# A change to a kernel

A Trainium2 kernel in raw Bass. Each change is traced through the code before it is run; then its result is given, and at the end why.

## The inputs

From the reference program:

~~~python
D_MODEL = 1024
BATCH = 1
SEQ = 256
DEPTH = 2
N_MIXERS = 2
N_GDN_LAYERS = (DEPTH + 1) // 2
N_SB_LAYERS = DEPTH // 2
GDN_HEAD_DIM = 128
GDN_QK_HEADS = D_MODEL // 128
GDN_V_HEADS = 2 * GDN_QK_HEADS
GDN_KEY_DIM = GDN_QK_HEADS * GDN_HEAD_DIM
GDN_VAL_DIM = GDN_V_HEADS * GDN_HEAD_DIM
GDN_CONV_K = 4
GDN_CONV_DIM = 2 * GDN_KEY_DIM + GDN_VAL_DIM
GDN_IN_DIM = GDN_CONV_DIM + GDN_VAL_DIM + 2 * GDN_V_HEADS
GDN_CHUNK = 64
SB_HEAD_DIM = 128
SB_HEADS = D_MODEL // SB_HEAD_DIM
SB_DIM = SB_HEADS * SB_HEAD_DIM
SB_BLOCK = 128
FF_DIM = 7 * D_MODEL // 2
N_EXPERTS = 8
TOP_K = 2
DEEPNORM_ALPHA = (2.0 * DEPTH) ** 0.25
DEEPNORM_BETA = (8.0 * DEPTH) ** -0.25
LN_EPS = 1e-5
RMS_EPS = 1e-6
kernel_name = 'hybrid_gdn_stickbreak_moe_deepnorm'
~~~

The reference program's inputs, by name, type and shape:

~~~text
x: float32 [1, 256, 1024]
gdn_w_in: float32 [1, 1024, 6176]
gdn_conv_w: float32 [1, 4, 4096]
gdn_a_log: float32 [1, 16]
gdn_dt_bias: float32 [1, 16]
gdn_norm_w: float32 [1, 128]
gdn_w_out: float32 [1, 2048, 1024]
sb_w_in: float32 [1, 1024, 3072]
sb_w_out: float32 [1, 1024, 1024]
ffn_w_gate: float32 [1, 1024, 3584]
ffn_w_up: float32 [1, 1024, 3584]
ffn_w_down: float32 [1, 3584, 1024]
moe_router: float32 [1, 1024, 8]
moe_w_gate: float32 [1, 8, 1024, 3584]
moe_w_up: float32 [1, 8, 1024, 3584]
moe_w_down: float32 [1, 8, 3584, 1024]
ln_g: float32 [2, 2, 1024]
ln_b: float32 [2, 2, 1024]
~~~

## The kernel

This version passes the check below. Parts that the changes do not touch are left out, as marked.

~~~python
from contextlib import ExitStack
import concourse.bass as bass
from concourse import mybir
ALU = mybir.AluOpType
ACT = mybir.ActivationFunctionType
AX_X = mybir.AxisListType.X
F32 = mybir.dt.float32
F32R = mybir.dt.float32r
I32 = mybir.dt.int32
ds = bass.ds
P = 128
SEQ = 256
NT = SEQ // P
D = 1024
KD = D // P
# ... lines 16 to 34 left out
SCALE = float(P) ** -0.5
# ... lines 36 to 41 left out
FFN_UNITS = 6 * FC
# ... lines 43 to 45 left out
U_FFN = U_OUT + OUT_UNITS
U_SBIN = U_FFN + FFN_UNITS
# ... lines 48 to 54 left out
class Stages:
    def __init__(self, sem, names, lead=False):
        self.sem = sem
        self.names = list(names)
        self.lead = len(self.names) if lead else 0
        assert len(set(self.names)) == len(self.names)
    def after(self, name, turn=0):
        return turn * len(self.names) + self.names.index(name) + 1 + self.lead
def hybrid_trunk(nc, x, gdn_w_in, gdn_conv_w, gdn_a_log, gdn_dt_bias, gdn_norm_w, gdn_w_out,
                 sb_w_in, sb_w_out, ffn_w_gate, ffn_w_up, ffn_w_down,
                 moe_router, moe_w_gate, moe_w_up, moe_w_down, ln_g, ln_b, out):
    with ExitStack() as ctx:
        def sb(name, shape, dt=F32, where=ctx):
            return where.enter_context(nc.sbuf_tensor(name, shape, dt))
        def sem(name):
            return ctx.enter_context(nc.semaphore(name))
        raw = sb("raw", [P, RAW, UNIT])
        w_hi = sb("w_hi", [P, SPLIT, UNIT], F32R)
        w_lo = sb("w_lo", [P, SPLIT, UNIT], F32R)
        X = sb("X", [P, NT, D])
        cst = sb("cst", [P, 7 + len(LEVELS), P])
# ... lines 76 to 82 stand in the diff
        rwh = sb("rwh", [P, KD, NE], F32R)
        rwl = sb("rwl", [P, KD, NE], F32R)
        stats = sb("stats", [P, NT, 2, 6])
        mv = sb("mv", [P, NT, 2])
        sdev = sb("sdev", [P, NT, 1])
        rstd = sb("rstd", [P, NT, 1])
        warm = sb("warm", [P, 4, 1])
        ps = ctx.enter_context(nc.psum_tensor("ps", [P, 8, 512], F32))
# ... lines 91 to 122 left out
        def lanes(first, k):
            return [first[:, 0], first[:, 1], spare[:, k, 0], spare[:, k, 1]]
        Ec, ETc, Xc, Dc, DTc, Cc = (lanes(b, k) for k, b in enumerate((E_, ET, XB, DB, DTB, CB)))
# ... lines 126 to 134 left out
        baT = kT[0:32, 0, :]
        gdn.close()
        late = ctx
        lnrow = sb("lnrow", [P, 2, D], F32, late)
        xTh = sb("xTh", [P, KD, SEQ], F32R, late)
# ... lines 140 to 149 stand in the diff
        fd = ExitStack()
        hs0 = sb("hs0", [P, NT, 512], F32, fd)
        hTh0 = sb("hTh0", [P, NT, 4, P], F32R, fd)
        hTl0 = sb("hTl0", [P, NT, 4, P], F32R, fd)
        fd.close()
# ... lines 155 to 182 left out
        unit_used = sem("unit_used")
# ... lines 184 to 189 left out
        A_pe = Stages(sem("A_pe"), ["t1A", "t1B", "t2A", "t2B"])
        A_act = Stages(sem("A_act"), ["preA", "c0A", "preB", "z", "siluA", "c0B", "tokA", "siluB", "tokB"], True)
        A_dve = Stages(sem("A_dve"), [f"{j}{m}{c}" for c in "AB" for j in (2, 1, 0) for m in range(4)])
        S_pe = Stages(sem("S_pe"), ["cw", "baT", "ba", "gc", "gl", "kT0", "kT1", "kT2", "kT3", "qT0", "qT1", "qT2", "qT3"])
        S_act = Stages(sem("S_act"), ["bah", "eb", "ax", "ex", "ea", "ln", "sq", "sd",
                                      "qT0", "qT1", "qT2", "qT3", "eg", "kd"])
        S_dve = Stages(sem("S_dve"), ["bal", "cw", "baT", "ba", "xdt", "b1", "b2", "sp", "g", "sq", "rs", "rq",
                                      "kT0", "kT1", "kT2", "kT3", "beg"])
        S_pool = Stages(sem("S_pool"), ["qn", "kn"])
        inv = LEVELS[1:]
        ln = range(LANES)
        C_pool = Stages(sem("C_pool"), ["G.0", "MB.0", "G.2", "MB.2", "MB.1", "MB.3", "G.1", "G.3"]
                        + [f"C{b}.{c}" for b in LEVELS for c in ln] + ["vb", "zn", "kd.0", "kd.1"])
        C_pe = Stages(sem("C_pe"), [f"{n}.{c}" for n in ("kk", "df", "dT", "T1") for c in ln]
# ... lines 204 to 206 left out
        C_act = Stages(sem("C_act"), ["cq"] + [f"{n}.{c}" for n in ("e", "eT") for c in ln]
                       + [f"{n}{b}.{c}" for b in inv for n in ("x", "d") for c in ln if b < 64 or n != "d"]
                       + [f"{n}.{g}" for n in ("v0s", "Ss", "v1s", "sq1") for g in range(GROUPS)], True)
        C_dve = Stages(sem("C_dve"), ["ck"] + [f"{n}.{c}" for c in ln for n in ("L1", "L")]
# ... lines 211 to 213 left out
                       + [f"{n}.{g}" for n in ("o0", "r1", "r", "sq0", "ss0", "o1a", "o1") for g in range(GROUPS)], True)
        O_pe, O_act, O_dve, O_pool = (Stages(sem(n), s) for n, s in (
            ("O_pe", [f"t{c}" for c in range(8)]),
            ("O_act", ["sd"] + [f"h{c}" for c in range(8)]),
            ("O_dve", ["rs", "g0", "g1", "l0", "g2", "l1", "g3", "l2", "g4", "l3", "g5", "l4", "l5", "l6", "l7"]),
            ("O_pool", ["n", "z"])))
        ln_dve = [Stages(sem(f"ln_dve{k}"), [n for n in ("r0", "sa0", "sb0", "ag0", "r1", "rc0", "g0", "b0",
                                                         "sa1", "sb1", "ag1", "rc1", "g1", "b1") if n[0] != "r" or n[1] == "c" or k < 3])
                  for k in range(4)]
        ln_act = [Stages(sem(f"ln_act{k}"), ["sd0", "sd1"]) for k in range(4)]
        y_done = sem("y_done")
        names = ("t", "s", "hh", "h", "hl")
# ... lines 226 to 234 stand in the diff
                                      "df", "sm", "p1", "p2", "mask", "cm1", "cm2", "comb", "rk1", "rk2",
                                      "cnt", "ov", "z0", "z1", "z2"] + [f"pre{e}" for e in range(1, NE)]
                       + [n + str(q) for q in range(MAX_OVER)
                          for n in ("in", "im", "pr", "sr", "ad", "pg", "sg", "pi", "si")]
                       + ["rt", "gt", "no", "nc", "ni", "xl", "xa"])
        K_pe = Stages(sem("K_pe"), ["hi", "lo", "tr"])
        K_act = Stages(sem("K_act"), ["hi", "gt"])
        K_dve = Stages(sem("K_dve"), ["s0", "s1", "l7", "l0"])
        yh_done, yl_done, scattered, added = sem("yh_done"), sem("yl_done"), sem("scattered"), sem("added")
        def cols(w, half, c0):
            return w[half * 512:(half + 1) * 512, ds(c0, 512)].rearrange("(k p) n -> p k n", p=P)
        def rows(w, r0):
            return w[ds(r0, 256), :].rearrange("(k p) n -> p k n", p=P)
# ... lines 248 to 251 left out
        def units(j, turn=0):
            return j + 6 * turn + 1 + CREDIT
        block = ctx.enter_context(nc.Block())
        @block.sync
        def _(sp):
            def load(j, turn, src, k):
                sp.wait_ge(lo_done, units(j - RAW, turn))
                sp.dma_start(raw[:, j % RAW, :].rearrange("p (k n) -> p k n", k=k), src)\
                  .then_inc(raw_in[j % RAW], 16)
            for t in range(NT):
                sp.dma_start(X[:, t], x[0, t * P:(t + 1) * P, :]).then_inc(x_in[t], 16)
# ... lines 263 to 266 left out
            for u in range(OUT_UNITS):
                if u == 2:
                    sp.wait_ge(C_dve.sem, C_dve.after("o1.1", TURNS - 1))
# ... lines 270 to 296 left out
            sp.wait_ge(R_dve.sem, R_dve.after("ni"))
# ... lines 298 to 304 left out
            for t in range(NT):
                sp.wait_ge(ln_dve[3].sem, ln_dve[3].after(f"b{t}"))
                sp.dma_start(out[0, t * P:(t + 1) * P, :], X[:, t]).then_inc(out_done, 16)
            sp.wait_ge(out_done, 16 * NT)
        @block.gpsimd
        def _(pool):
            nc.gpsimd.memset(IDENT, 0.0).then_inc(cst_step, 1)
# ... lines 312 to 317 left out
            nc.gpsimd.memset(zeros[:].bitcast(F32), 0.0).then_inc(cst_step, 1)
# ... lines 319 to 349 left out
            pool.wait_ge(unit_used, units(A_UNITS - 1))
            with pool.Fori(0, TURNS) as i:
                def triangle(dst, mask, v, c):
                    nc.gpsimd.tensor_tensor(dst[c], mask.unsqueeze(1).broadcast_to([P, HPG, P]),
                                            v[:, c % 2, ds(8 * i + 4 * (c // 2), HPG)].unsqueeze(2)
                                            .broadcast_to([P, HPG, P]), ALU.mult).then_inc(C_pool.sem, 1)
# ... lines 356 to 364 left out
                for b in LEVELS:
                    for c in range(LANES):
# ... lines 367 to 373 left out
                        nc.gpsimd.tensor_tensor(Cc[c], Ec[c], LEVEL[b].unsqueeze(1).broadcast_to([P, HPG, P]),
                                                ALU.mult).then_inc(C_pool.sem, 1)
# ... lines 376 to 398 left out
        def _(act):
# ... lines 400 to 411 left out
            def hi(j, turn=0):
                act.wait_ge(raw_in[j % RAW], 16 * (turn + j // RAW + 1))
                act.wait_ge(unit_used, units(j - SPLIT, turn))
                nc.scalar.activation(unit_hi(j), raw[:, j % RAW, :], ACT.Copy).then_inc(hi_done, 1)
# ... lines 416 to 448 left out
            def by_token(c, i):
                act.wait_ge(A_pe.sem, A_pe.after("t2" + "AB"[c], i))
                nc.scalar.activation(tok[:, ds(i * 8 + 4 * c, 4), :, :],
                                     ps[:, 4 + 2 * c:6 + 2 * c, :].rearrange("p t (m d) -> p m t d", d=P),
                                     ACT.Copy).then_inc(A_act.sem, 1)
            def project(i, first=False):
# ... lines 455 to 467 left out
                act.wait_ge(unit_used, units(1, i))
                nc.scalar.activation(pre[:, 0], ps[:, 0:2, :], ACT.Copy).then_inc(A_act.sem, 1)
                hi(6, i)
                first_tap(0, i)
                act.wait_ge(unit_used, units(3, i))
                nc.scalar.activation(pre[:, 1], ps[:, 2:4, :], ACT.Copy).then_inc(A_act.sem, 1)
                hi(7, i)
                act.wait_ge(unit_used, units(5, i))
                nc.scalar.activation(zs[:, :, ds(i * 512, 512)], ps[:, 0:2, :], ACT.Silu).then_inc(A_act.sem, 1)
            project(0, True)
            act.wait_ge(S_dve.sem, S_dve.after("ba"))
            nc.scalar.activation(beta[:], ba[:, :, 0:VH], ACT.Exp, scale=-1.0).then_inc(S_act.sem, 1)
            act.wait_ge(S_dve.sem, S_dve.after("xdt"))
            nc.scalar.activation(axdt[:], xdt[:], ACT.Abs).then_inc(S_act.sem, 1)
            act.wait_ge(S_act.sem, S_act.after("ax"))
            nc.scalar.activation(axdt[:], axdt[:], ACT.Exp, scale=-1.0).then_inc(S_act.sem, 1)
            nc.scalar.activation(negA[:], negA[:], ACT.Exp).then_inc(S_act.sem, 1)
            act.wait_ge(S_act.sem, S_act.after("ex"))
            nc.scalar.activation(lsp[:], axdt[:], ACT.Ln, bias=1.0).then_inc(S_act.sem, 1)
# ... lines 487 to 496 left out
            nc.scalar.activation(rsn[:], ssq[:], ACT.Sqrt, bias=RMS_EPS).then_inc(S_act.sem, 1)
# ... lines 498 to 503 left out
            for q, bank in enumerate((3, 0, 1, 4)):
                act.wait_ge(S_pe.sem, S_pe.after(f"qT{q}"))
                nc.scalar.activation(tok[:, 2 * q:2 * q + 2].rearrange("p h t d -> p (h t d)"), ps[:, bank, :],
                                     ACT.Copy).then_inc(S_act.sem, 1)
            act.wait_ge(S_pe.sem, S_pe.after("gl"))
            nc.scalar.activation(eg1[:], ps[:, 2, 0:VH], ACT.Exp).then_inc(S_act.sem, 1)
            nc.scalar.activation(kdec[:], ps[:, 2, VH:2 * VH], ACT.Exp).then_inc(S_act.sem, 1)
            act.wait_ge(lo_done, units(A_UNITS - 1))
            act.wait_ge(S_act.sem, S_act.after("qT3"))
            with act.Fori(0, TURNS) as i:
# ... lines 514 to 516 left out
                for n, dst in (("df", Ec), ("dT", ETc)):
                    for c in range(LANES):
                        act.wait_ge(C_pe.sem, C_pe.after(f"{n}.{c}", i))
                        nc.scalar.activation(flat(dst[c]), ps[:, 4 + c, :], ACT.Exp).then_inc(C_act.sem, 1)
                for b in inv:
                    for c in range(LANES):
                        act.wait_ge(C_pe.sem, C_pe.after(f"X{b}.{c}", i))
                        nc.scalar.activation(flat(Xc[c]), ps[:, c, :], ACT.Copy).then_inc(C_act.sem, 1)
                    for c in range(LANES):
                        if b < 64:
                            act.wait_ge(C_pe.sem, C_pe.after(f"T{b}.{c}", i))
                            nc.scalar.activation(flat(Dc[c]), ps[:, 4 + c, :], ACT.Copy).then_inc(C_act.sem, 1)
                for n, dst, bank in (("v0", Xc, 0), ("S", Cc, 1)):
                    for grp in range(GROUPS):
                        act.wait_ge(C_pe.sem, C_pe.after(f"{n}.{grp}", i))
                        nc.scalar.activation(flat(dst[2 * grp]), ps[:, 2 * grp + bank, :], ACT.Copy).then_inc(C_act.sem, 1)
                for grp in range(GROUPS):
                    act.wait_ge(C_pe.sem, C_pe.after(f"v1.{grp}", i))
                    nc.scalar.activation(flat(Xc[2 * grp + 1]), ps[:, 2 * grp + 1, :], ACT.Copy).then_inc(C_act.sem, 1)
                for grp, scratch in enumerate((E_[:, 1], CB[:, 0])):
                    act.wait_ge(C_dve.sem, C_dve.after(f"o1.{grp}", i))
# ... lines 538 to 545 left out
            nc.scalar.activation(rsn[:], ssq[:], ACT.Sqrt, scale=1.0 / P, bias=RMS_EPS).then_inc(O_act.sem, 1)
# ... lines 547 to 556 left out
            def ffn(base, turn, S, done, tiles, g_bank, t_bank, hs, hTh):
                def silu(n, gate):
                    act.wait_ge(unit_used, gate)
                    act.wait_ge(S["t"], n + 1)
                    nc.scalar.activation(hs[:], ps[:, g_bank:g_bank + tiles, :], ACT.Silu).then_inc(S["s"], 1)
                def hidden(n):
                    act.wait_ge(S["t"], n + 2)
                    nc.scalar.activation(hTh[:].rearrange("p t m d -> p t (m d)"), ps[:, t_bank:t_bank + tiles, :],
                                         ACT.Copy).then_inc(S["hh"], 1)
# ... lines 566 to 568 left out
                hi(base + 4, turn)
                hi(base + 5, turn)
                hidden(done)
                with act.Fori(0, FC - 1) as c:
                    hi(base + 6, turn + c)
                    hi(base + 7, turn + c)
                    hi(base + 8, turn + c)
                    silu(done + c + 1, units(base + 5, turn + c))
                    hi(base + 9, turn + c)
                    hi(base + 10, turn + c)
                    hi(base + 11, turn + c)
                    hidden(done + c + 1)
                return turn + FC - 1
            act.wait_ge(ln_dve[0].sem, ln_dve[0].after("b1"))
            load_ln(1)
            end = ffn(U_FFN, 0, dense, 0, NT, 0, 2, hs0, hTh0)
            hi(U_FFN + 6, end)
            hi(U_FFN + 7, end)
# ... lines 587 to 613 stand in the diff
            act.wait_ge(ln_dve[2].sem, ln_dve[2].after("b1"))
            load_ln(3)
            act.wait_ge(R_dve.sem, R_dve.after("df"))
            nc.scalar.activation(rs["ex"][:], rs["df"][:], ACT.Exp).then_inc(R_act.sem, 1)
            nc.scalar.activation(Xh[:], X[:], ACT.Copy).then_inc(R_act.sem, 1)
            def gathered(r):
                act.wait_ge(K_pe.sem, K_pe.after("hi", r))
                nc.scalar.activation(xeh[:].rearrange("p k s -> p (k s)"), ps[:, 5:7, :].rearrange("p b n -> p (b n)"),
                                     ACT.Copy).then_inc(K_act.sem, 1)
            def slots(r):
                act.wait_ge(K_pe.sem, K_pe.after("tr", r))
                nc.scalar.activation(GTr[:], ps[:, 1, 0:SEQ], ACT.Copy).then_inc(K_act.sem, 1)
# ... lines 626 to 629 left out
            with act.Fori(0, n) as r:
# ... lines 631 to 633 left out
                act.wait_ge(unit_used, units(U_MOE + 5, end))
                nc.scalar.activation(Yh[:], ps[:, 2:4, :].rearrange("p b n -> p (b n)"), ACT.Copy).then_inc(yh_done, 1)
# ... lines 636 to 640 left out
        def _(pe):
            pe.sem_inc(unit_used, CREDIT)
# ... lines 643 to 655 left out
            def wide(j, turn, half, banks, xh, xl):
                pe.wait_ge(lo_done, units(j, turn))
                for t, bank in enumerate(banks):
                    last = wide_tile(j, half, bank, t, xh, xl)
                return last.then_inc(unit_used, 1)
            def wide_first(j, k, banks, xh, xl):
                for t, bank in enumerate(banks):
                    for half in range(2):
                        pe.wait_ge(xt_lo, 4 * k + 2 * t + half + 1)
                        if t == 0:
                            pe.wait_ge(lo_done, units(j + half))
                        last = wide_tile(j + half, half, bank, t, xh, xl)
                        if t == NT - 1:
                            last.then_inc(unit_used, 1)
            def deep(j, turn, banks, lhs, start, stop, final=False):
                pe.wait_ge(lo_done, units(j, turn))
# ... lines 672 to 680 left out
                return last.then_inc(unit_used, 1)
# ... lines 682 to 691 left out
            def to_channels(c, i):
                pe.wait_ge(A_act.sem, A_act.after("pre" + "AB"[c], i))
                pe.wait_ge(A_act.sem, A_act.after("tok" + "AB"[c], i - 1))
                for m in range(4):
                    for t in range(NT):
                        o = (m % 2) * SEQ + t * P
                        last = nc.tensor.transpose(ps[:, 4 + 2 * c + m // 2, o:o + P], pre[:, c, t, m * P:(m + 1) * P],
                                                   IDENT)
                last.then_inc(A_pe.sem, 1)
# ... lines 701 to 707 left out
            def project(i, first=False):
# ... lines 709 to 715 left out
                if first:
                    pe.wait_ge(small_in, SMALL)
                    nc.tensor.transpose(ps[:, 5, 0:P], cwr, IDENT).then_inc(S_pe.sem, 1)
# ... lines 719 to 769 left out
            with pe.Fori(0, TURNS) as i:
# ... lines 771 to 780 left out
                pe.wait_ge(C_dve.sem, C_dve.after("o1.1", i - 1))
# ... lines 782 to 821 left out
                for grp in range(GROUPS):
                    c0 = 2 * grp
                    pe.wait_ge(C_dve.sem, C_dve.after(f"u64.{c0}", i))
                    heads(c0, lambda h: DTc[c0][:, h, :], lambda h: tok[:, ds(16 + 8 * i + HPG * grp + h, 1), 0, :]
                          .rearrange("p a d -> p (a d)"))
                for grp in range(GROUPS):
                    c0 = 2 * grp
# ... lines 829 to 833 left out
                for grp in range(GROUPS):
                    c0 = 2 * grp
                    pe.wait_ge(C_dve.sem, C_dve.after(f"u64.{c0 + 1}", i))
# ... lines 837 to 839 left out
                for grp in range(GROUPS):
                    c0 = 2 * grp
                    pe.wait_ge(C_dve.sem, C_dve.after(f"r.{grp}", i))
                    heads(c0 + 1, lambda h: DTc[c0 + 1][:, h, :], lambda h: Cc[c0 + 1][:, h, :])
                for grp in range(GROUPS):
                    c0 = 2 * grp
                    pe.wait_ge(C_act.sem, C_act.after(f"v1s.{grp}", i))
                    heads(c0, lambda h: ETc[c0 + 1][:, h, :], lambda h: Xc[c0 + 1][:, h, :])
            pe.wait_ge(C_dve.sem, C_dve.after("o1.1", TURNS - 1))
# ... lines 849 to 867 left out
            def ffn(base, turn, S, done, xh, xl, hs, hTh, hTl, g_banks, u_banks, t_banks, y_banks, before_last=None):
                tiles = range(len(g_banks))
                def chunk(j, turn, n, down):
                    pe.wait_ge(S["s"], n + 1)
                    if len(tiles) == NT and not down:
                        wide_first(j, 1, g_banks, xh, xl)
                    else:
                        wide(j, turn, 0, g_banks, xh, xl)
                        wide(j + 1, turn, 1, g_banks, xh, xl)
                    pe.wait_ge(S["h"], n + 1)
                    if u_banks == t_banks:
                        pe.wait_ge(S["hl"], n + 1)
                    wide(j + 2, turn, 0, u_banks, xh, xl)
                    wide(j + 3, turn, 1, u_banks, xh, xl)
                    if down:
                        down_units(j + 4, turn, n)
                    pe.wait_ge(S["h"], n + 2)
                    pe.wait_ge(S["hl"], n + 1)
                    for t in tiles:
                        for m in range(4):
                            last = nc.tensor.transpose(ps[:, t_banks[t], m * P:(m + 1) * P], hs[:, t, m * P:(m + 1) * P],
                                                       IDENT)
                    last.then_inc(S["t"], 1)
                def down_units(j, turn, n, final=False):
                    pe.wait_ge(S["hl"], n + 1)
                    for half in range(2):
                        deep(j + half, turn, y_banks,
                             lambda t, k: (hTh[:, t, 2 * half + k, :], hTl[:, t, 2 * half + k, :]), False, False,
# ... lines 896 to 903 stand in the diff
                    before_last()
                down_units(base + 4, turn + FC - 1, done + FC, len(tiles) == NT)
            def normalized(k):
                return lambda t: (ln_dve[k].sem, ln_dve[k].after(f"b{t}"))
            transpose_x(4, normalized(0))
# ... lines 909 to 960 stand in the diff
            transpose_x(4, normalized(2))
            pe.wait_ge(R_dve.sem, R_dve.after("rwl"))
            for t in range(NT):
                pe.wait_ge(xt_lo, 12 + 2 * (t + 1))
                for k in range(KD):
                    last = split3(ps[:, 0, t * NE:(t + 1) * NE], xTh[:, k, t * P:(t + 1) * P], xTl[:, k, t * P:(t + 1) * P],
# ... lines 967 to 970 left out
            nc.tensor.matmul(ps[:, 1, 0:NE], LT, mask[:, 0, :], start=True, stop=True)
            nc.tensor.matmul(ps[:, 1, NE:2 * NE], LT, mask[:, 1, :], start=True, stop=False)
# ... lines 973 to 975 left out
            def gather(r):
                pe.wait_ge(K_dve.sem, K_dve.after("s1", r))
                for part, (src, banks) in enumerate(((Xh, (5, 6)), (Xl, (7, 0)))):
# ... lines 979 to 992 left out
            with pe.Fori(0, n) as r:
                pe.wait_ge(K_act.sem, K_act.after("gt", r))
                pe.wait_ge(K_dve.sem, K_dve.after("l0", r))
# ... lines 996 to 1001 left out
                pe.wait_ge(K_act.sem, K_act.after("hi", r + 1))
# ... lines 1003 to 1011 left out
        def _(dve):
# ... lines 1013 to 1019 left out
            def lo(j, turn=0):
                dve.wait_ge(hi_done, j + 6 * turn + 1)
                V.tensor_tensor(unit_lo(j), raw[:, j % RAW, :], unit_hi(j).bitcast(F32), ALU.subtract).then_inc(lo_done, 1)
# ... lines 1023 to 1028 left out
            def layer_norm(k, y_bank, y_unit, th=None, tl=None, bank=None):
                L, A = ln_dve[k], ln_act[k]
                def residual(t):
                    if y_bank is not None:
                        if t == 0:
                            dve.wait_ge(y_done, k + 1)
                        else:
                            dve.wait_ge(unit_used, units(y_unit))
                        V.scalar_tensor_tensor(out=X[:, t], in0=X[:, t], scalar=ALPHA,
                                               in1=ps[:, y_bank + 2 * t:y_bank + 2 * t + 2, :].rearrange("p b n -> p (b n)"),
                                               op0=ALU.mult, op1=ALU.add).then_inc(L.sem, 1)
# ... lines 1040 to 1046 left out
                def scaled(t):
                    dve.wait_ge(A.sem, A.after(f"sd{t}"))
                    V.reciprocal(rstd[:, t], sdev[:, t]).then_inc(L.sem, 1)
                    V.scalar_tensor_tensor(out=X[:, t], in0=X[:, t], scalar=mv[:, t, 0:1], in1=lnrow[:, 0, :],
                                           op0=ALU.subtract, op1=ALU.mult).then_inc(L.sem, 1)
                    dve.wait_ge(L.sem, L.after(f"g{t}"))
                    V.scalar_tensor_tensor(out=X[:, t], in0=X[:, t], scalar=rstd[:, t], in1=lnrow[:, 1, :],
                                           op0=ALU.mult, op1=ALU.add).then_inc(L.sem, 1)
# ... lines 1055 to 1073 left out
            def convolve(c, i):
                for j in (2, 1, 0):
                    for m in range(4):
# ... lines 1077 to 1079 left out
                        if s == 1:
                            dve.wait_ge(A_act.sem, A_act.after("c0" + "AB"[c], i))
# ... lines 1082 to 1114 left out
            dve.wait_ge(S_dve.sem, S_dve.after("sp"))
            V.scalar_tensor_tensor(out=g[:], in0=xdt[:], scalar=-1.0, in1=negA[:].unsqueeze(1).broadcast_to([P, NT, VH]),
                                   op0=ALU.mult, op1=ALU.mult).then_inc(S_dve.sem, 1)
# ... lines 1118 to 1128 left out
            V.tensor_scalar(rsn[:, 0:QK], rsn[:, 0:QK], SCALE, None, ALU.mult).then_inc(S_dve.sem, 1)
# ... lines 1130 to 1137 left out
            V.tensor_tensor(beg1[:], beta[:, 1, :], eg1[:], ALU.mult).then_inc(S_dve.sem, 1)
            dve.wait_ge(S_dve.sem, S_dve.after("kT3"))
            dve.wait_ge(A_act.sem, A_act.after("tokB", 3))
            with dve.Fori(0, TURNS) as i:
                dve.wait_ge(C_pe.sem, C_pe.after("PK.1", i - 1))
                V.tensor_copy(kTc[:], kT[:, ds(4 * i, 4), :]).then_inc(C_dve.sem, 1)
# ... lines 1144 to 1147 left out
                for c in range(LANES):
                    e4 = Ec[c].rearrange("p (q r) d -> p q r d", r=2)
                    dve.wait_ge(C_act.sem, C_act.after(f"e.{c}", i))
                    V.tensor_tensor(e4, e4, pairs(ps[:, c, 0:2 * P]), ALU.mult).then_inc(C_dve.sem, 1)
                    dve.wait_ge(C_dve.sem, C_dve.after(f"L1.{c}", i))
                    dve.wait_ge(C_pool.sem, C_pool.after(f"MB.{c}", i))
                    V.tensor_tensor(Ec[c], Ec[c], Dc[c], ALU.mult).then_inc(C_dve.sem, 1)
                for c in range(LANES):
                    t4 = ETc[c].rearrange("p (q r) d -> p q r d", r=2)
                    dve.wait_ge(C_act.sem, C_act.after(f"eT.{c}", i))
                    V.tensor_tensor(t4, t4, pairs(ps[:, c, 2 * P:4 * P]), ALU.mult).then_inc(C_dve.sem, 1)
                for c in range(LANES):
                    dve.wait_ge(C_pool.sem, C_pool.after(f"C1.{c}", i))
                    V.tensor_tensor(Dc[c], four(IDENT), Cc[c], ALU.subtract).then_inc(C_dve.sem, 1)
# ... lines 1162 to 1164 left out
                for b in inv:
# ... lines 1166 to 1168 left out
                    if b == 2:
                        for c in range(LANES):
                            dve.wait_ge(C_dve.sem, C_dve.after(f"A1.{c}", i))
                            V.tensor_tensor(ETc[c], ETc[c], four(LE), ALU.mult).then_inc(C_dve.sem, 1)
# ... lines 1173 to 1181 left out
                for grp in range(GROUPS):
                    r = Cc[2 * grp + 1]
                    dve.wait_ge(C_pe.sem, C_pe.after(f"PK.{grp}", i))
                    V.tensor_tensor(r, heads(4 + 2 * grp), per_head(beg1, grp), ALU.mult).then_inc(C_dve.sem, 1)
# ... lines 1186 to 1189 left out
                for grp, scratch in enumerate((E_[:, 0], DTB[:, 0])):
                    dve.wait_ge(C_dve.sem, C_dve.after(f"o0.{grp}", i))
                    V.tensor_tensor(scratch, o(grp, 0), o(grp, 0), ALU.mult).then_inc(C_dve.sem, 1)
                for grp, scratch in enumerate((E_[:, 0], DTB[:, 0])):
                    dve.wait_ge(C_dve.sem, C_dve.after(f"sq0.{grp}", i))
                    V.tensor_reduce(ssq[:, ds(8 * i + HPG * grp, HPG), 0], scratch, AX_X, ALU.add).then_inc(C_dve.sem, 1)
# ... lines 1196 to 1199 left out
                for grp in range(GROUPS):
                    dve.wait_ge(C_pe.sem, C_pe.after(f"AV.{grp}", i))
                    dve.wait_ge(C_dve.sem, C_dve.after(f"o1a.{grp}", i))
                    V.tensor_tensor(o(grp, 1), Cc[2 * grp + 1], heads(2 * grp), ALU.add).then_inc(C_dve.sem, 1)
# ... lines 1204 to 1227 left out
            def ffn(base, turn, S, done, tiles, u_bank, t_bank, hs, hTh, hTl):
                def hidden(n, up):
                    dve.wait_ge(unit_used, up)
                    dve.wait_ge(S["s"], n + 2)
                    V.tensor_tensor(hs[:], hs[:], ps[:, u_bank:u_bank + tiles, :], ALU.mult).then_inc(S["h"], 1)
# ... lines 1233 to 1236 left out
                lo(base + 2, turn)
                lo(base + 3, turn)
                hidden(done, units(base + 3, turn))
                lo(base + 4, turn)
                lo(base + 5, turn)
                hidden_lo(done)
                with dve.Fori(0, FC - 1) as c:
                    for j in (6, 7, 8, 9):
                        lo(base + j, turn + c)
                    hidden(done + c + 1, units(base + 7, turn + c))
                    lo(base + 10, turn + c)
                    lo(base + 11, turn + c)
                    hidden_lo(done + c + 1)
                return turn + FC - 1
            end = ffn(U_FFN, 0, dense, 0, NT, 2, 2, hs0, hTh0, hTl0)
# ... lines 1252 to 1277 stand in the diff
            layer_norm(2, 0, U_SBOUT + SBOUT_UNITS - 1, xTh, xTl, 4)
            def step(name, ins):
                ins.then_inc(R_dve.sem, 1)
                dve.wait_ge(R_dve.sem, R_dve.after(name))
            def experts(v):
                return v.broadcast_to([P, NT, NE])
            idx = iota[:, 0:NE].unsqueeze(1).broadcast_to([P, NT, NE])
            dve.wait_ge(R_pe.sem, R_pe.after("lg"))
            step("lg", V.tensor_copy(rt["lg"][:].rearrange("p t e -> p (t e)"), ps[:, 0, 0:NT * NE]))
            for lg, m, eq, ca, i_, oh, rest in (("lg", "m1", "eq1", "ca", "i1", "oh1", "l2"),
                                                ("l2", "m2", "eq2", "c2", "i2", "oh2", None)):
                step(m, V.tensor_reduce(rs[m][:], rt[lg][:], AX_X, ALU.max))
                step(eq, V.tensor_tensor(rt[eq][:], rt[lg][:], experts(rs[m][:]), ALU.is_ge))
                step(ca, V.scalar_tensor_tensor(out=rt[ca][:], in0=rt[eq][:], scalar=-99.0, in1=idx, op0=ALU.mult,
                                                op1=ALU.add))
                step(i_, V.tensor_reduce(rs[i_][:], rt[ca][:], AX_X, ALU.min))
                step(oh, V.tensor_tensor(rt[oh][:], rt[ca][:], experts(rs[i_][:]), ALU.is_equal))
# ... lines 1295 to 1340 left out
            def select(r):
                for t in range(NT):
                    V.tensor_scalar(G[:, t, :], iota[:], ranks[:, t, ds(r, 1)], None, ALU.is_equal).then_inc(K_dve.sem, 1)
            def gathered(r):
                dve.wait_ge(K_pe.sem, K_pe.after("lo", r))
# ... lines 1346 to 1383 left out
~~~

## The check

Each version is built for the chip and then run in the instruction-level simulator with its race detector on. The run must end, and the outputs must be finite and agree with the reference within bounds. A version can fail by a data race, a semaphore race, a deadlock, NaN or inf, wrong values, a read of memory that it has not written, or a refusal by the build. The simulator fills memory that was never written with NaN and refuses most reads of bytes that still belong to an earlier tile. The race detector takes semaphore waits and drains, with what follows from them, as order. Queue order serves between TensorE's matmuls and transposes, except in the row-tile case below; on another engine it does not order a compute instruction's write after an earlier compute instruction's read, whatever the distance. It also counts as data races, when nothing orders them, two engines on one PSUM bank and 32-partition quadrant, reads included; two matmuls from different row tiles of one tiling mode into one bank and quadrant; and two Pool instructions in which different Q7 cores both read or both write the same 16 partitions, the cores being counted from each operand's start partition. A wait on an engine's compute instruction covers its earlier compute instructions. Most reads of SBUF or PSUM bytes last written under another tensor's name are refused, padding included.

## Change 1, to the kernel above

~~~diff
--- before.py
+++ after.py
@@ -76,7 +76,7 @@
         IDENT, LE, GT, LT, NGE, ONES, NONES = (cst[:, i, :] for i in range(7))
         LEVEL = {b: cst[:, 7 + i, :] for i, b in enumerate(LEVELS)}
         iota = sb("iota", [P, P])
-        zeros = sb("zeros", [P, 512], F32R)
+        zeros = sb("zeros", [P, 256], F32R)
         bah = sb("bah", [P, KD, 32], F32R)
         bal = sb("bal", [P, KD, 32], F32R)
         rw = sb("rw", [P, KD, NE])
@@ -140,10 +140,9 @@
         xTl = sb("xTl", [P, KD, SEQ], F32R, late)
         fs = ExitStack()
         qkv = sb("qkv", [P, NT, 3 * D], F32, fs)
-        qTs = sb("qTs", [P, 4, SEQ], F32, fs)
-        kTs = sb("kTs", [P, 4, SEQ], F32, fs)
-        att = sb("att", [P, 4, 384], F32, fs)
-        spl = sb("spl", [P, 4, 384], F32, fs)
+        qTs = sb("qTs", [P, 2, 4, SEQ], F32, fs)
+        kTs = sb("kTs", [P, 2, 4, SEQ], F32, fs)
+        spl = sb("spl", [P, 2, 4, 384], F32, fs)
         aTh = sb("aTh", [P, SBH, SEQ], F32R, fs)
         aTl = sb("aTl", [P, SBH, SEQ], F32R, fs)
         fs.close()
@@ -226,9 +225,10 @@
         dense = {n: sem("dense_" + n) for n in names}
         moe = {n: sem("moe_" + n) for n in names}
         B_act = Stages(sem("B_act"), ["c0", "c1", "c2"], True)
-        T_pe = Stages(sem("T_pe"), ["q", "k", "z", "R", "o"])
-        T_act = Stages(sem("T_act"), ["q", "a", "e", "l", "p", "oh"])
-        T_dve = Stages(sem("T_dve"), ["k", "sp", "m0", "m1", "mn", "n0", "n1", "ol"])
+        T_pe = Stages(sem("T_pe"), ["qk0", "z0", "qk1", "z1", "R0", "R1", "o0", "o1"])
+        T_act = Stages(sem("T_act"), ["q0", "a0", "e0", "l0", "q1", "a1", "e1", "l1", "p0", "p1", "oh0", "oh1"])
+        T_dve = Stages(sem("T_dve"), ["k0", "k1", "sp0", "ma0", "mb0", "mn0", "sp1", "ma1", "mb1", "na0", "nb0", "mn1",
+                                      "na1", "nb1", "ol0", "ol1"])
         R_pe = Stages(sem("R_pe"), ["lg", "rk"])
         R_act = Stages(sem("R_act"), ["rwh", "ex", "xh"])
         R_dve = Stages(sem("R_dve"), ["rwl", "lg", "m1", "eq1", "ca", "i1", "oh1", "l2", "m2", "eq2", "c2", "i2", "oh2",
@@ -587,27 +587,52 @@
             layer_norm(1, xTh, 0)
             act.wait_ge(ln_dve[1].sem, ln_dve[1].after("b1"))
             load_ln(2)
-            with act.Fori(0, 2) as i:
-                for c, (bank, ahead) in enumerate(((4, (2, 3)), (6, (4,)), (0, (5, 6)))):
-                    for j in ahead:
-                        hi(U_SBIN + j, i)
-                    act.wait_ge(unit_used, units(U_SBIN + 2 * c + 1, i))
-                    nc.scalar.activation(qkv[:, :, ds(i * 1536 + c * 512, 512)], ps[:, bank:bank + 2, :], ACT.Copy)\
-                      .then_inc(B_act.sem, 1)
-                hi(U_SBIN + 7, i)
+            def chunk(c, bank, i):
+                act.wait_ge(unit_used, units(U_SBIN + 2 * c + 1, i))
+                nc.scalar.activation(qkv[:, :, i * 1536 + c * 512:i * 1536 + c * 512 + 512], ps[:, bank:bank + 2, :],
+                                     ACT.Copy).then_inc(B_act.sem, 1)
+            def queries(grp):
+                act.wait_ge(T_pe.sem, T_pe.after(f"qk{grp}"))
+                nc.scalar.activation(qTs[:, grp], ps[:, 4 * grp:4 * grp + 4, 0:SEQ], ACT.Copy, scale=SCALE)\
+                  .then_inc(T_act.sem, 1)
+            def exponential(grp):
+                act.wait_ge(T_pe.sem, T_pe.after(f"z{grp}"))
+                nc.scalar.activation(spl[:, grp], ps[:, 4 * grp:4 * grp + 4, 0:384], ACT.Abs).then_inc(T_act.sem, 1)
+                act.wait_ge(T_act.sem, T_act.after(f"a{grp}"))
+                nc.scalar.activation(spl[:, grp], spl[:, grp], ACT.Exp, scale=-1.0).then_inc(T_act.sem, 1)
+            def logarithm(grp):
+                act.wait_ge(T_act.sem, T_act.after(f"e{grp}"))
+                nc.scalar.activation(spl[:, grp], spl[:, grp], ACT.Ln, bias=1.0).then_inc(T_act.sem, 1)
+            for j in (2, 3):
+                hi(U_SBIN + j)
+            chunk(0, 4, 0)
+            hi(U_SBIN + 4)
+            chunk(1, 6, 0)
+            for j in (5, 6):
+                hi(U_SBIN + j)
+            chunk(2, 0, 0)
+            for j in (7, 8, 9):
+                hi(U_SBIN + j)
+            chunk(0, 4, 1)
+            queries(0)
+            hi(U_SBIN + 10)
+            chunk(1, 6, 1)
+            for j in (11, 12):
+                hi(U_SBIN + j)
+            exponential(0)
+            chunk(2, 4, 1)
+            hi(U_SBIN + 13)
+            logarithm(0)
+            queries(1)
+            exponential(1)
+            logarithm(1)
             for grp in range(2):
-                act.wait_ge(T_pe.sem, T_pe.after("q", grp))
-                nc.scalar.activation(qTs[:], ps[:, 0:4, 0:SEQ], ACT.Copy, scale=SCALE).then_inc(T_act.sem, 1)
-                act.wait_ge(T_pe.sem, T_pe.after("z", grp))
-                nc.scalar.activation(spl[:], ps[:, 0:4, 0:384], ACT.Abs).then_inc(T_act.sem, 1)
-                act.wait_ge(T_act.sem, T_act.after("a", grp))
-                nc.scalar.activation(spl[:], spl[:], ACT.Exp, scale=-1.0).then_inc(T_act.sem, 1)
-                act.wait_ge(T_act.sem, T_act.after("e", grp))
-                nc.scalar.activation(spl[:], spl[:], ACT.Ln, bias=1.0).then_inc(T_act.sem, 1)
-                act.wait_ge(T_dve.sem, T_dve.after("mn", grp))
-                nc.scalar.activation(att[:], att[:], ACT.Exp).then_inc(T_act.sem, 1)
-                act.wait_ge(T_pe.sem, T_pe.after("o", grp))
-                nc.scalar.activation(aTh[:, 4 * grp:4 * grp + 4, :], ps[:, 4:8, 0:SEQ], ACT.Copy).then_inc(T_act.sem, 1)
+                act.wait_ge(T_dve.sem, T_dve.after(f"mn{grp}"))
+                nc.scalar.activation(spl[:, grp], spl[:, grp], ACT.Exp).then_inc(T_act.sem, 1)
+            for grp in range(2):
+                act.wait_ge(T_pe.sem, T_pe.after(f"o{grp}"))
+                nc.scalar.activation(aTh[:, 4 * grp:4 * grp + 4, :], ps[:, 4 * grp:4 * grp + 4, 0:SEQ], ACT.Copy)\
+                  .then_inc(T_act.sem, 1)
             for u in range(SBOUT_UNITS):
                 hi(U_SBOUT + 2 + u)
             layer_norm(2, xTh, 4)
@@ -896,8 +921,9 @@
                              final and half == 1)
                 chunk(base, turn, done, False)
                 for bank in y_banks:
-                    for half in range(2):
-                        nc.tensor.matmul(ps[:, bank + half, :], zeros[:, 0:P], zeros[:], start=True, stop=True)
+                    for quarter in range(4):
+                        nc.tensor.matmul(ps[:, bank + quarter // 2, quarter % 2 * 256:quarter % 2 * 256 + 256],
+                                         zeros[:, 0:P], zeros[:], start=True, stop=True)
                 with pe.Fori(0, FC - 1) as c:
                     chunk(base + 4, turn + c, done + c + 1, True)
                 if before_last:
@@ -909,52 +935,63 @@
             ffn(U_FFN, 0, dense, 0, xTh, xTl, hs0, hTh0, hTl0, (0, 1), (2, 3), (2, 3), (4, 6))
             transpose_x(0, normalized(1))
             wide_first(U_SBIN, 2, (4, 5), xTh, xTl)
-            def sb_chunks(i, first):
-                for c, bank in enumerate((4, 6, 0)):
-                    if c >= first:
-                        pe.wait_ge(B_act.sem, B_act.after(f"c{c}", i - 1))
-                        wide(U_SBIN + 2 * c, i, 0, (bank, bank + 1), xTh, xTl)
-                        wide(U_SBIN + 2 * c + 1, i, 1, (bank, bank + 1), xTh, xTl)
-            sb_chunks(0, 1)
-            sb_chunks(1, 0)
-            pe.wait_ge(B_act.sem, B_act.after("c2", 1))
-            for grp in range(2):
-                for part, b0 in ((0, 0), (1, 4)):
-                    if grp and part:
-                        pe.wait_ge(T_act.sem, T_act.after("oh", 0))
-                        pe.wait_ge(T_dve.sem, T_dve.after("ol", 0))
-                    for h in range(4):
+            def chunk(c, bank, i):
+                wide(U_SBIN + 2 * c, i, 0, (bank, bank + 1), xTh, xTl)
+                wide(U_SBIN + 2 * c + 1, i, 1, (bank, bank + 1), xTh, xTl)
+            def to_channels(grp):
+                for h in range(4):
+                    for part in range(2):
                         for t in range(NT):
                             c = part * D + (4 * grp + h) * P
-                            last = nc.tensor.transpose(ps[:, b0 + h, t * P:(t + 1) * P], qkv[:, t, c:c + P], IDENT)
-                    last.then_inc(T_pe.sem, 1)
-                pe.wait_ge(T_act.sem, T_act.after("q", grp))
-                pe.wait_ge(T_dve.sem, T_dve.after("k", grp))
+                            o = part * SEQ + t * P
+                            last = nc.tensor.transpose(ps[:, 4 * grp + h, o:o + P], qkv[:, t, c:c + P], IDENT)
+                last.then_inc(T_pe.sem, 1)
+            def scores(grp):
+                pe.wait_ge(T_act.sem, T_act.after(f"q{grp}"))
+                pe.wait_ge(T_dve.sem, T_dve.after(f"k{grp}"))
                 for h in range(4):
-                    nc.tensor.matmul(ps[:, h, 0:SEQ], kTs[:, h, 0:P], qTs[:, h, :], start=True, stop=False,
+                    bank = 4 * grp + h
+                    nc.tensor.matmul(ps[:, bank, 0:SEQ], kTs[:, grp, h, 0:P], qTs[:, grp, h, :], start=True, stop=False,
                                      skip_group_check=True)
-                    last = nc.tensor.matmul(ps[:, h, SEQ:384], kTs[:, h, P:SEQ], qTs[:, h, P:SEQ], start=False, stop=False,
+                    last = nc.tensor.matmul(ps[:, bank, SEQ:384], kTs[:, grp, h, P:SEQ], qTs[:, grp, h, P:SEQ],
+                                            start=False, stop=False, skip_group_check=True)
+                last.then_inc(T_pe.sem, 1)
+            chunk(1, 6, 0)
+            chunk(2, 0, 0)
+            pe.wait_ge(B_act.sem, B_act.after("c0", 0))
+            chunk(0, 4, 1)
+            pe.wait_ge(B_act.sem, B_act.after("c2", 0))
+            to_channels(0)
+            chunk(1, 6, 1)
+            scores(0)
+            pe.wait_ge(B_act.sem, B_act.after("c0", 1))
+            chunk(2, 4, 1)
+            pe.wait_ge(B_act.sem, B_act.after("c2", 1))
+            to_channels(1)
+            scores(1)
+            for grp in range(2):
+                pe.wait_ge(T_dve.sem, T_dve.after(f"mb{grp}"))
+                for h in range(4):
+                    bank = 4 * grp + h
+                    nc.tensor.matmul(ps[:, bank, 0:SEQ], NGE, spl[:, grp, h, 0:SEQ], start=False, stop=False,
+                                     skip_group_check=True)
+                    nc.tensor.matmul(ps[:, bank, P:SEQ], NONES, spl[:, grp, h, SEQ:384], start=False, stop=False,
+                                     skip_group_check=True)
+                    last = nc.tensor.matmul(ps[:, bank, SEQ:384], NGE, spl[:, grp, h, SEQ:384], start=False, stop=True,
                                             skip_group_check=True)
                 last.then_inc(T_pe.sem, 1)
-                pe.wait_ge(T_dve.sem, T_dve.after("m1", grp))
-                for h in range(4):
-                    nc.tensor.matmul(ps[:, h, 0:SEQ], NGE, spl[:, h, 0:SEQ], start=False, stop=False, skip_group_check=True)
-                    nc.tensor.matmul(ps[:, h, P:SEQ], NONES, spl[:, h, SEQ:384], start=False, stop=False,
-                                     skip_group_check=True)
-                    last = nc.tensor.matmul(ps[:, h, SEQ:384], NGE, spl[:, h, SEQ:384], start=False, stop=True,
-                                            skip_group_check=True)
-                last.then_inc(T_pe.sem, 1)
-                pe.wait_ge(T_dve.sem, T_dve.after("n1", grp))
+            for grp in range(2):
+                pe.wait_ge(T_dve.sem, T_dve.after(f"nb{grp}"))
                 for h in range(4):
                     c = 2 * D + (4 * grp + h) * P
-                    nc.tensor.matmul(ps[:, 4 + h, 0:SEQ], qkv[:, 0, c:c + P], att[:, h, 0:SEQ], start=True, stop=False,
+                    bank = 4 * grp + h
+                    nc.tensor.matmul(ps[:, bank, 0:SEQ], qkv[:, 0, c:c + P], spl[:, grp, h, 0:SEQ], start=True, stop=False,
                                      skip_group_check=True)
-                    last = nc.tensor.matmul(ps[:, 4 + h, P:SEQ], qkv[:, 1, c:c + P], att[:, h, SEQ:384], start=False,
+                    last = nc.tensor.matmul(ps[:, bank, P:SEQ], qkv[:, 1, c:c + P], spl[:, grp, h, SEQ:384], start=False,
                                             stop=True, skip_group_check=True)
                 last.then_inc(T_pe.sem, 1)
-            pe.wait_ge(T_act.sem, T_act.after("oh", 1))
-            pe.wait_ge(T_dve.sem, T_dve.after("ol", 1))
             for u in range(SBOUT_UNITS):
+                pe.wait_ge(T_dve.sem, T_dve.after(f"ol{u // 2}"))
                 deep(U_SBOUT + u, 0, (0, 2), lambda t, k: (aTh[:, 2 * u + k, t * P:(t + 1) * P],
                                                            aTl[:, 2 * u + k, t * P:(t + 1) * P]),
                      u == 0, u == SBOUT_UNITS - 1, u == SBOUT_UNITS - 1)
@@ -1252,26 +1289,40 @@
             lo(U_FFN + 6, end)
             lo(U_FFN + 7, end)
             layer_norm(1, 4, U_FFN + FFN_UNITS - 1, xTh, xTl, 0)
-            with dve.Fori(0, 2) as i:
-                for j in range(2, 8):
-                    lo(U_SBIN + j, i)
+            for_diag = LT.unsqueeze(1).broadcast_to([P, 4, P])
+            def keys(grp):
+                dve.wait_ge(T_pe.sem, T_pe.after(f"qk{grp}"))
+                V.tensor_copy(kTs[:, grp], ps[:, 4 * grp:4 * grp + 4, SEQ:2 * SEQ]).then_inc(T_dve.sem, 1)
+            def masked(grp):
+                for w in (slice(0, P), slice(SEQ, 384)):
+                    V.tensor_tensor(spl[:, grp, :, w], spl[:, grp, :, w], for_diag, ALU.mult).then_inc(T_dve.sem, 1)
+            def softplus(grp):
+                dve.wait_ge(T_act.sem, T_act.after(f"l{grp}"))
+                V.scalar_tensor_tensor(out=spl[:, grp], in0=ps[:, 4 * grp:4 * grp + 4, 0:384], scalar=0.0, in1=spl[:, grp],
+                                       op0=ALU.max, op1=ALU.add).then_inc(T_dve.sem, 1)
+                dve.wait_ge(T_dve.sem, T_dve.after(f"sp{grp}"))
+                masked(grp)
+            def exponent(grp):
+                dve.wait_ge(T_pe.sem, T_pe.after(f"R{grp}"))
+                V.tensor_scalar(spl[:, grp], ps[:, 4 * grp:4 * grp + 4, 0:384], 0.0, None, ALU.min).then_inc(T_dve.sem, 1)
+            def weights(grp):
+                dve.wait_ge(T_act.sem, T_act.after(f"p{grp}"))
+                masked(grp)
+            for j in range(2, 10):
+                lo(U_SBIN + j)
+            keys(0)
+            for j in range(10, 14):
+                lo(U_SBIN + j)
+            keys(1)
+            softplus(0)
+            exponent(0)
+            softplus(1)
+            weights(0)
+            exponent(1)
+            weights(1)
             for grp in range(2):
-                for_diag = LT.unsqueeze(1).broadcast_to([P, 4, P])
-                dve.wait_ge(T_pe.sem, T_pe.after("k", grp))
-                V.tensor_copy(kTs[:], ps[:, 4:8, 0:SEQ]).then_inc(T_dve.sem, 1)
-                dve.wait_ge(T_act.sem, T_act.after("l", grp))
-                V.scalar_tensor_tensor(out=spl[:], in0=ps[:, 0:4, 0:384], scalar=0.0, in1=spl[:], op0=ALU.max, op1=ALU.add)\
-                 .then_inc(T_dve.sem, 1)
-                dve.wait_ge(T_dve.sem, T_dve.after("sp", grp))
-                for w in (slice(0, P), slice(SEQ, 384)):
-                    V.tensor_tensor(spl[:, :, w], spl[:, :, w], for_diag, ALU.mult).then_inc(T_dve.sem, 1)
-                dve.wait_ge(T_pe.sem, T_pe.after("R", grp))
-                V.tensor_scalar(att[:], ps[:, 0:4, 0:384], 0.0, None, ALU.min).then_inc(T_dve.sem, 1)
-                dve.wait_ge(T_act.sem, T_act.after("p", grp))
-                for w in (slice(0, P), slice(SEQ, 384)):
-                    V.tensor_tensor(att[:, :, w], att[:, :, w], for_diag, ALU.mult).then_inc(T_dve.sem, 1)
-                dve.wait_ge(T_act.sem, T_act.after("oh", grp))
-                V.tensor_tensor(aTl[:, 4 * grp:4 * grp + 4, :], ps[:, 4:8, 0:SEQ],
+                dve.wait_ge(T_act.sem, T_act.after(f"oh{grp}"))
+                V.tensor_tensor(aTl[:, 4 * grp:4 * grp + 4, :], ps[:, 4 * grp:4 * grp + 4, 0:SEQ],
                                 aTh[:, 4 * grp:4 * grp + 4, :].bitcast(F32), ALU.subtract).then_inc(T_dve.sem, 1)
             for u in range(SBOUT_UNITS):
                 lo(U_SBOUT + 2 + u)
~~~

### Trace

1. Hunks in order.
- `zeros` shrinks from [P, 512] to [P, 256].
- `qTs`, `kTs`, `spl` gain a group axis of 2; `att` is dropped.
- `T_pe`, `T_act`, `T_dve` get per-group stage names in one turn.
- ScalarE: the loop is unrolled; `chunk` uses banks 4, 6, 0, 4, 6, 4; `queries`, `exponential`, `logarithm` are interleaved; group g uses banks 4g to 4g+3.
- TensorE `ffn`: zeroing by four matmuls of 256 columns.
- TensorE attention: `to_channels` puts q in columns 0:256 and k in columns 256:512 of bank 4g+h; scores, R and o share that bank; `deep` waits on `ol{u // 2}`.
- VectorE: `keys`, `softplus`, `exponent`, `weights`, interleaved with `lo`.

2. Space. Per partition before: `qTs` 4096 B, `kTs` 4096, `att` 6144, `spl` 6144, total 20480. After: 8192 + 8192 + 12288 = 28672. `zeros` gives back 1024 B, so the net is at most +7168 B. The lines that size `raw`, `tok` and the rest are left out, so no total can be formed.

3. Zeroing. Quarters 0 to 3 give (bank, 0:256), (bank, 256:512), (bank+1, 0:256), (bank+1, 256:512), each with `start=True`. Does the second quarter spoil the first? The Trainium skill, "PSUM — Partial Sum Buffer", states that such a matmul clears the written-bits of the whole bank and leaves the data. Columns 0:256 therefore hold 0 with bits clear, and the first `deep` with start False overwrites there and adds onto 0 in 256:512. Both give the same sum. `nc.gpsimd.memset(zeros[:].bitcast(F32), 0.0)` follows the new shape.

4. Stage counts against program order.
- TensorE increments: qk0=1, z0=2, qk1=3, z1=4, R0=5, R1=6, o0=7, o1=8, matching `to_channels(0)`, `scores(0)`, `to_channels(1)`, `scores(1)` and the two loops.
- ScalarE: `queries(0)` q0=1, `exponential(0)` a0=2, e0=3, `logarithm(0)` l0=4, then q1=5, a1=6, e1=7, l1=8, p0, p1, oh0, oh1 = 9 to 12.
- VectorE: k0=1, k1=2, `softplus(0)` 3, 4, 5, `exponent(0)` mn0=6, `softplus(1)` 7, 8, 9, `weights(0)` 10, 11, `exponent(1)` mn1=12, `weights(1)` 13, 14, ol0=15, ol1=16.
All three lists agree with the code.

5. Unit indices. The old loop ran `hi(U_SBIN + j, i)` for j = 2..7, i = 0, 1, which is units 2..13. The new code has hi 2,3 / 4 / 5,6 / 7,8,9 / 10 / 11,12 / 13 and lo 2..9, 10..13, the same twelve in the same order. The `raw_in` count `16 * (turn + j // RAW + 1)` for (j+6, 0) equals that for (j, 1) when RAW is 6, the stride the loops need; RAW and SPLIT are left out.

6. Is there a cycle? TensorE `scores(0)` needs q0 and k0. q0 follows `chunk(0, 4, 1)` on ScalarE (unit 7 used), and k0 follows `lo(U_SBIN + 9)`; neither needs a TensorE step later than `to_channels(0)`. `chunk(1, 6, 1)` needs lo 8 and 9, issued before `keys(0)`. `chunk(2, 4, 1)` needs lo 10, 11, which need hi 10, 11; hi 10 is issued after `queries(0)`, hi 11 also after ScalarE's `chunk(1, 6, 1)`. `keys(1)` follows lo 13; hi 13 follows ScalarE's `chunk(2, 4, 1)`, which TensorE feeds before `to_channels(1)`. R0 needs mb0, after k1 and l0; `exponent(0)` waits on R0, which follows `scores(1)`, which needs only q1 and k1. The chain advances without a loop.

7. Projection bank reuse. `chunk(0, 4, 1)` rewrites banks 4, 5 behind `B_act.after("c0", 0)`. `chunk(1, 6, 1)` rewrites banks 6, 7 with no wait of its own; the earlier `pe.wait_ge(B_act.sem, B_act.after("c2", 0))` covers ScalarE's c1 read. `chunk(2, 4, 1)` is behind `B_act.after("c0", 1)`. `to_channels(1)` writes banks 4 to 7 behind `B_act.after("c2", 1)`. `to_channels(0)` writes banks 0, 1 behind c2 of turn 0. Each reuse has its wait.

8. Does `to_channels(0)` read written `qkv`? With D = 1024, group 0 reads q columns 0:512 and k columns 1024:1536. Those are c0 and c2 of turn 0, covered by the wait on c2. Group 1 reads 512:1024 and 1536:2048; the values at 2048:3072 come from c1 and c2 of turn 1, covered before the o matmuls.

9. The readers of the transposed banks. `queries(0)` on ScalarE waits `T_pe.after("qk0")` = 1 and reads `ps[:, 0:4, 0:SEQ]`. `keys(0)` on VectorE waits the same value 1 and reads `ps[:, 0:4, SEQ:2 * SEQ]`. Both cover banks 0 to 3 on all 128 partitions. In the old code q lay in banks 0:4 and k in banks 4:8, so the two engines met in no bank.

Does any wait order them? Before `keys(0)` VectorE's last wait is in `lo(U_SBIN + 9)`: `dve.wait_ge(hi_done, j + 6 * turn + 1)`. ScalarE issues hi 9 before `chunk(0, 4, 1)` and `queries(0)`, so this wait does not reach the q copy. Before `queries(0)` ScalarE waits on `raw_in`, `unit_used` up to unit 7 and `T_pe`; TensorE's only wait on k0 comes in `scores(0)`, after those increments. `keys` has no wait on `T_act` q0 and `queries` none on `T_dve` k0. The Trainium skill, same page, states that a ScalarE read and a VectorE read of one bank and quadrant collide even at disjoint columns, and the check counts that pair as a race. The two reads are unordered and are released by one increment.

10. Group 1. `keys(1)` follows lo 13, whose wait covers hi 13; ScalarE issues `queries(1)` after hi 13. Both wait on qk1 = 3 and read banks 4 to 7, which repeats the conflict.

11. Remaining places. `softplus` reads PSUM after l{grp}, covering the Abs read. R waits mb{grp}, covering the softplus read. `exponent` overwrites `spl` after R{grp}, the last TensorE read of it. The o matmuls wait nb{grp}, after mn{grp}. The `aTl` read waits oh{grp}, which separates the two engines. `deep` for u = 0 writes banks 0 to 3 behind ol0 and reads heads 0, 1; u = 2 reads heads 4, 5 behind ol1. The `kTs` and `qTs` groups are written under their names before `scores` reads them.

12. Weighing. Counts, indices and bank reuse close, and no cycle appears. The space growth of 7168 B cannot be totalled from the printed lines. The fault shown by the code is the unordered pair `queries(0)` and `keys(0)` on banks 0 to 3, present on every schedule, and repeated for group 1. The forecast is a data race, a PSUM bank conflict between ScalarE and VectorE.

Verdict before the run: it fails with a data race (chance of passing: 4 in 100).

### Result

The version failed with a data race.

~~~text
PsumBankConflict: PSUM bank conflict (core 0): Activation READ(ps) and the earlier DVE READ(ps) both use PSUM bank 0, partitions 0-31, and nothing orders them: the earlier instruction is DVE instruction #443 and engine Activation is only synchronized with DVE instructions through #440.
Prior Instruction I-6065 : DVE TensorCopy wait:S[T_pe]>=1 out=[dt.float32@kTs_set:[[2048, 128], [1, 1024]]] in=[dt.float32@ps_set+256:[[4096, 128], [512, 4], [1, 256]]]  update:S[T_dve]++1
Current Instruction I-1809 : ACT Activation wait:S[T_pe]>=1 out=[dt.float32@qTs_set:[[2048, 128], [1, 1024]]] in=[dt.float32@ps_set:[[4096, 128], [512, 4], [1, 256]], 0, 0.08838834764831845, 0] func=ActivationFunctionType.Copy  update:S[T_act]++1
~~~

## Trying a fix

Steps 9 and 10 found this fault. The current instruction I-1809 is the ScalarE copy of `queries(0)`, the prior I-6065 is the VectorE copy of `keys(0)`; each waits only for `T_pe` at 1. A repair can order the pair in both groups; a `T_act` wait in `keys` does so.

~~~diff
--- before.py
+++ after.py
@@ -1293,4 +1293,5 @@
             def keys(grp):
                 dve.wait_ge(T_pe.sem, T_pe.after(f"qk{grp}"))
+                dve.wait_ge(T_act.sem, T_act.after(f"q{grp}"))
                 V.tensor_copy(kTs[:, grp], ps[:, 4 * grp:4 * grp + 4, SEQ:2 * SEQ]).then_inc(T_dve.sem, 1)
             def masked(grp):
~~~

Each key copy now starts after the query copy of its group, so the two engines meet in no bank at once. The new waits close no cycle: `queries(0)` needs nothing past `lo(U_SBIN + 9)`, and `queries(1)` needs k0 and units up to 13, all issued before `keys(1)`. The counts 1 and 5 are unchanged. The later `T_act` increments a0 and a1 follow through z and k. What remains is a fault hidden later, in overlaid memory or left-out lines. Chance of passing: 88 in 100.

The patched version passed the check.

The run confirms that the one added wait clears the pair of both groups and closes no cycle in the simulator; the patched version was not run on a chip. The patch cures the fault. It gives up the overlap of the q copy and the k copy within each group, and keeps all of the change. A wait on k{grp} in `queries` is another place where the pair could be ordered.

## Why change 1 failed

The rule that decides the case comes from the check, which counts two engines on one PSUM bank and 32-partition quadrant as a race when nothing orders them, reads included. Before the change q and k lay in separate sets of four banks, and that kept the two copies apart without any wait between them.

A chip can be harmed too, where the two unordered reads overlap in time. The Trainium skill, "PSUM — Partial Sum Buffer", states that a ScalarE read and a VectorE read of one bank and quadrant raise `PSUM_COLLISION` even at disjoint columns, and that colliding readers mostly get wrong data; this agrees with the message. A chip run of this version: not run.

The trace in hindsight. The forecast was right, and step 9 decided it. Step 10's repeat on banks 4 to 7 is not in the message, which names only the pair of group 0; the patched version lacks it, because the added wait uses `q{grp}`. Step 2 left the space total open on left-out lines; the build accepted the growth of at most 7168 B. Step 5 left `RAW` and `SPLIT` open, which are left out. Step 11 calls R{grp} the last TensorE read of `spl`; that holds for the softplus values only, since the o matmuls read `spl` again, as the weights, behind nb{grp}. The patched version, different in one wait, settles those doubts and step 3's zeroing for the simulator.

To carry over. When a change packs two results into different columns of one PSUM bank, list every engine that reads or writes that bank in the same 32-partition quadrant, and look for waits, direct or through another engine, that order their accesses. A common wait on the TensorE producer releases both together and does not order them.
